# A change to a kernel

A Trainium2 kernel in Tile for eight cores. Each change is traced through the code before it is run; then its result is given, and at the end why.

## The inputs

From the reference program:

~~~python
D_MODEL = 1024
BATCH = 1
SEQ = 1024
DEPTH = 1
GRID_W = 64
CTX_LEN = 256
RET_HEADS = 4
RET_DK = D_MODEL // RET_HEADS
RET_DV = 2 * RET_DK
RET_CHUNK = 128
DIFF_DH = 64
DIFF_HEADS = D_MODEL // (2 * DIFF_DH)
DIFF_BLOCK = 128
D_FF = ((8 * D_MODEL // 3 + 127) // 128) * 128
CONV_W = 3
ROPE_BASE = 10000.0
LN_EPS = 1e-5
RET_Q = RET_HEADS * RET_DK
RET_V = RET_HEADS * RET_DV
DIFF_QK = DIFF_HEADS * 2 * DIFF_DH
DIFF_V = DIFF_HEADS * 2 * DIFF_DH
IN_SIZES = (RET_Q, RET_Q, RET_V, RET_V, DIFF_QK, DIFF_QK, DIFF_V, D_MODEL, D_MODEL)
N_IN = 2 * RET_Q + 2 * RET_V + 2 * DIFF_QK + DIFF_V + 2 * D_MODEL
kernel_name = 'hybrid_retention_diffattn_dit_layer'
_drawn_inputs = setup_float32
def setup_float32(seed: int = 0) -> dict:
    key = jax.random.key(0)
    ks = jax.random.split(key, 24)
    L, D = DEPTH, D_MODEL
    beta = (8.0 * DEPTH) ** -0.25
    def nrm(k, shape, scale):
        return scale * jax.random.normal(k, shape, jnp.float32)
    gamma0 = 1.0 - 2.0 ** (-5.0 - np.arange(RET_HEADS, dtype=np.float32))
    logit0 = jnp.asarray(np.log(gamma0 / (1.0 - gamma0)), jnp.float32)
    return {
        'x': nrm(ks[0], (BATCH, SEQ, D), 1.0),
        'c': nrm(ks[1], (BATCH, D), 1.0),
        'ctx': nrm(ks[2], (BATCH, CTX_LEN, D), 1.0),
        'c_ctx': nrm(ks[3], (D,), 1.0),
        'ln_in_g': 1.0 + nrm(ks[4], (D,), 0.02),
        'ln_in_b': nrm(ks[5], (D,), 0.02),
        'w_mod': nrm(ks[6], (L, D, 6 * D), 0.5 * D ** -0.5),
        'b_mod': nrm(ks[7], (L, 6 * D), 0.02),
        'w_in': nrm(ks[8], (L, D, N_IN), D ** -0.5),
        'b_gate': nrm(ks[9], (L, 2 * D), 0.02),
        'ret_decay_logit': logit0 + nrm(ks[10], (L, 2, RET_HEADS), 0.1),
        'diff_lambda': nrm(ks[11], (L, 4, DIFF_DH), 0.1),
        'diff_subln_g': 1.0 + nrm(ks[12], (L, 2 * DIFF_DH), 0.02),
        'w_ret_out': nrm(ks[13], (L, RET_V, D), RET_V ** -0.5),
        'w_diff_out': nrm(ks[14], (L, DIFF_V, D), DIFF_V ** -0.5),
        'w_o': nrm(ks[15], (L, D, D), beta * D ** -0.5),
        'ln1_g': 1.0 + nrm(ks[16], (L, D), 0.02),
        'ln1_b': nrm(ks[17], (L, D), 0.02),
        'w_up': nrm(ks[18], (L, D, 2 * D_FF), D ** -0.5),
        'conv_w': nrm(ks[19], (L, CONV_W, D_FF), CONV_W ** -0.5),
        'conv_b': nrm(ks[20], (L, D_FF), 0.02),
        'w_down': nrm(ks[21], (L, D_FF, D), beta * D_FF ** -0.5),
        'ln2_g': 1.0 + nrm(ks[22], (L, D), 0.02),
        'ln2_b': nrm(ks[23], (L, D), 0.02),
    }
def setup_float32(seed=0):
    import zlib
    import numpy as np
    out = dict(_drawn_inputs(seed))
    spreads = {}
    factors = {'ctx': 4.415,
     'c_ctx': 3.025,
     'ln_in_g': 2.85,
     'b_mod': 4.496,
     'b_gate': 49.618,
     'ret_decay_logit': 26.12,
     'diff_lambda': 8.0,
     'diff_subln_g': 64.0,
     'ln1_g': 7.673,
     'ln1_b': 7.745,
     'conv_b': 24.853,
     'ln2_g': 7.934,
     'ln2_b': 8.21,
     'ln_in_b': 5.235}
    for name, (base, spread) in spreads.items():
        noise = np.random.default_rng([zlib.crc32(name.encode()), seed]).standard_normal(out[name].shape)
        drawn = base * np.exp(spread * noise) if base else spread * noise
        out[name] = jnp.asarray(drawn.astype(out[name].dtype))
    for name, factor in factors.items():
        out[name] = (out[name] * factor).astype(out[name].dtype)
    return out
def setup_inputs():
    return {k: jnp.asarray(v).astype(jnp.bfloat16) for k, v in setup_float32(0).items()}
~~~

## The kernel

This version passes the check below. Parts that the changes do not touch are left out, as marked.

~~~python
import numpy as np
import ml_dtypes
from contextlib import ExitStack
import concourse.bass as bass
from concourse.libnrt import get_dma_mask_from_physical, logical_to_physical_core_id
from concourse.replica_groups import CoreAddress
from concourse import mybir
BF = mybir.dt.bfloat16
F32 = mybir.dt.float32
F32R = mybir.dt.float32r
F16 = mybir.dt.float16
AF = mybir.ActivationFunctionType
OP = mybir.AluOpType
AX = mybir.AxisListType.X
EPS = 1e-5
ALPHA = 2.0 ** 0.25
GROUP = [list(range(8))]
OFF_QR, OFF_KR, OFF_VR, OFF_GR = 0, 1024, 2048, 4096
OFF_QD, OFF_KD, OFF_VD, OFF_GATE = 6144, 7168, 8192, 9216
NFF = 22
NW = 8
NW2 = 8
C_COSR, C_SINR = 0, 1024
C_WV = 2048
C_QF, C_QB = 2052, 2308
C_DP, C_DN = 2564, 3076
C_END = 3588
def input_shard_spec():
    m = ("core_a", "core_b", "hbm")
    return {"x": (None, m, None), "ctx": (None, m, None)}
def _axial(head_dim):
    half = head_dim // 2
    inv = (10000.0 ** (-(np.arange(0, half, 2, dtype=np.float32) / half))).astype(np.float32)
    row = np.repeat(np.arange(16, dtype=np.float32), 64)
    col = np.tile(np.arange(64, dtype=np.float32), 16)
    return np.concatenate([row[:, None] * inv, col[:, None] * inv], axis=-1)
# ... lines 37 to 52 left out
def _table_d():
    ad = np.tile(_axial(64).T, (4, 1))
    return np.concatenate([np.cos(ad), np.sin(ad)], axis=1).astype(np.float16)
def _table_i():
    t = np.zeros((128, 256), np.float32)
    t[:, 0:128] = np.eye(128)
    for p in range(128):
        if p % 64 < 32:
            t[p + 32, 128 + p] = -1.0
        else:
            t[p - 32, 128 + p] = 1.0
    return t
def _route(arm, r):
    me = logical_to_physical_core_id(arm.logical, arm.node_id_4)
    to = logical_to_physical_core_id(arm.logical - arm.logical % 8 + r, arm.node_id_4)
    a = CoreAddress.from_physical(to)
    return a.pnc, a.rid, get_dma_mask_from_physical(me, to)
def kernel(tc, ins, outs):
    nc = tc.nc
    out = outs[0]
    V, S, G, T, SP = nc.vector, nc.scalar, nc.gpsimd, nc.tensor, nc.sync
# ... lines 74 to 87 left out
    with ExitStack() as es:
# ... lines 89 to 91 left out
        def B(name, dt=F32):
            return pp.tile([128, 512 if dt == F32 else 1024], dt, name=name, tag="B", bufs=8)
        def W(name, dt=BF):
            return wp.tile([128, 4096 if dt in (BF, F16) else 2048], dt, name=name, tag="W")
        def const(shape, dt, name):
            return cp.tile(shape, dt, name=name)
        def kv(ap, k=8):
            return ap.rearrange("p (k n) -> p k n", k=k)
        def rows(ap):
            return ap.rearrange("(n f) -> n f", f=128)
        def sync(a, b):
            tc.add_manual_dep(a.ins, b.ins.name, mybir.DependencyInfo(mybir.DependencyClass.Sync, mybir.DependencyReason.DATA), reason="pace")
        def after(a, b):
            tc.add_manual_dep(a.ins, b.ins.name, mybir.DependencyInfo(mybir.DependencyClass.NoSync, mybir.DependencyReason.DATA), reason="order")
        chain, gate = [], []
        def ld(o_, i_, depth=2):
            d = SP.dma_start(out=o_, in_=i_)
            if len(chain) >= depth:
                sync(d, chain[-depth])
            elif gate:
                sync(d, gate[0])
            chain.append(d)
            return d
# ... lines 115 to 117 left out
        tp = sEarly.enter_context(tc.sbuf_pool(name="tmp", bufs=2))
        def at(shape, dt, name):
            return ap_.tile(shape, dt, name=name)
        def et(shape, dt, name):
            return ep.tile(shape, dt, name=name)
# ... lines 123 to 126 left out
        identf = ep.tile([128, 256], F32, name="identf", tag="pt", bufs=10)
        SP.dma_start(out=identf[:], in_=tab_i[:, :])
        vecA = const([16, 128], BF, "vecA")
        S.dma_start(out=vecA[0:8, :], in_=rows(ins["c"][0]))
        S.dma_start(out=vecA[8:16, :], in_=rows(ins["c_ctx"][:]))
        lg = const([128, 2], BF, "lg")
        S.dma_start(out=lg[:], in_=ins["ret_decay_logit"][0][:, bass.ds(hd, 1)].rearrange("a b -> b a").partition_broadcast(128).rearrange("p b a -> p (b a)"))
# ... lines 134 to 141 left out
        for nm, ap, n in [("lig", ins["ln_in_g"][:], 8),
                          ("lib", ins["ln_in_b"][:], 8), ("bmod", ins["b_mod"][0], 48),
                          ("l1g", ins["ln1_g"][0], 8), ("l1b", ins["ln1_b"][0], 8)]:
# ... lines 145 to 148 left out
        ident = const([128, 128], BF, "ident")
# ... lines 150 to 157 left out
        HK = [(0, 3), (3, 6), (6, 8)]
# ... lines 159 to 164 left out
        G.memset(mhalf[:], -0.5)
        def rsqrt(dst, src, n, scale=None, np_=128):
            tmp = const([128, n], F32, "rs_" + dst.name)
            if scale is None:
                V.tensor_scalar(out=tmp[0:np_, :], in0=src, scalar1=EPS, scalar2=None, op0=OP.add)
            else:
                V.tensor_scalar(out=tmp[0:np_, :], in0=src, scalar1=scale, scalar2=EPS, op0=OP.mult, op1=OP.add)
            return G.tensor_tensor(out=dst[0:np_, :], in0=tmp[0:np_, :], in1=mhalf[0:np_, 0:n], op=OP.pow)
        mv = const([128, 2, 2], F32, "mv")
        xrow = const([128, 1024], F16, "xrow")
        crow = ep.tile([32, 1024], F16, name="crow", tag="pt", bufs=10)
        def ln_stats(a, src, np_):
            st = const([128, 2, 6], F32, "st%d" % a)
            bn = [V.bn_stats(st[0:np_, i, :], src[:, i * 512:(i + 1) * 512]) for i in range(2)]
            aggr = V.bn_aggr(mv[0:np_, a, :], st[0:np_].rearrange("p a b -> p (a b)"))
            rs = const([128, 1], F32, "rs0_%d" % a)
            return bn, aggr, rsqrt(rs, mv[0:np_, a, 1:2], 1, np_=np_), rs
# ... lines 182 to 190 left out
        ps = B("colps", BF)
# ... lines 192 to 196 left out
        V.tensor_scalar(out=ch[:], in0=colA[:], scalar1=0.5, scalar2=None, op0=OP.mult)
# ... lines 198 to 202 left out
        V.tensor_tensor(out=cond[:, :, 2:4].rearrange("p k s -> p s k"), in0=condf[:].rearrange("p (s k) -> p s k", s=2),
                        in1=cond[:, :, 0:2].rearrange("p k s -> p s k"), op=OP.subtract)
# ... lines 205 to 215 left out
        ps = B("modps")
# ... lines 217 to 224 left out
        V.tensor_scalar(out=crow[:], in0=cown, scalar1=mv[0:32, 1, 0:1], scalar2=rsc[0:32, :], op0=OP.subtract, op1=OP.mult)
        ps = B("psc", F16)
# ... lines 227 to 237 left out
        V.tensor_scalar(out=la[:], in0=lgf[:], scalar1=-1.0, scalar2=None, op0=OP.mult)
        V.tensor_tensor(out=lb_[:], in0=lgf[:], in1=la[:], op=OP.min)
        after(S.activation(le[:], lb_[:], AF.Exp), xca)
        S.activation(ll[:], le[:], AF.Ln, bias=1.0)
        V.tensor_scalar(out=lm[:], in0=lgf[:], scalar1=0.0, scalar2=None, op0=OP.min)
        V.tensor_tensor(out=ld_[:], in0=lm[:], in1=ll[:], op=OP.subtract)
        col1 = const([128, 80], F32, "col1")
        ps = B("colps", BF)
        T.transpose(ps[:, 0:80], vec1[:], ident[0:80, 0:80])
        V.tensor_copy(col1[:], ps[:, 0:80])
        def c1(nm):
            return col1[:, pos1[nm][0]:pos1[nm][1]]
        hT = at([128, 8, 1024], BF, "hT")
        hcT = at([128, 8, 256], BF, "hcT")
        qaug = [et([128, 1024], BF, "qaug%d" % c) for c in range(2)]
        kaug = [et([128, 1280], BF, "kaug%d" % c) for c in range(2)]
        bm = c1("bmod")
        GB = const([128, 2, 2, 8], F32, "GB")
        mdone = []
        cc0 = tc.collective(replica_groups=GROUP, shared_outs=[mod1r[:], hct] + hxt, sems=5)
        with cc0 as cc:
            incs = []
# ... lines 260 to 263 left out
            incc = cc.remote_dma_broadcast_einops(hct, cT16[:].rearrange("p k t -> p (k t)"), remote_sem=cc.sems[4], repeat="R p f -> S p R f")
            cc.wait_inc(cc.sems[3], incm, acquire=[mod1r[:]])
            m1 = mod1r[:].rearrange("p r (b s) -> p s (r b)", s=2)
            for s in range(2):
# ... lines 268 to 275 left out
            for i, (a, b) in enumerate(HK):
                cc.wait_inc(cc.sems[i], incs[i], acquire=[hxt[i]])
                hv = hxt[i].rearrange("p r (k t) -> p r k t", t=128)
                for k in range(a, b):
                    mdone.append(V.tensor_scalar(out=hT[:, k, :].rearrange("p (r t) -> p r t", r=8), in0=hv[:, :, k - a, :], scalar1=GB[:, 0, 0, k:k + 1], scalar2=GB[:, 0, 1, k:k + 1], op0=OP.mult, op1=OP.add))
            cc.wait_inc(cc.sems[4], incc, acquire=[hct])
            hv = hct.rearrange("p r (k t) -> p r k t", t=32)
            for k in range(8):
# ... lines 284 to 298 left out
        for nm, ap, n in [("bg", ins["b_gate"][0], 16), ("cb", ins["conv_b"][0], 22),
                          ("cw0", ins["conv_w"][0][0], 22), ("cw1", ins["conv_w"][0][1], 22),
                          ("cw2", ins["conv_w"][0][2], 22), ("sub", ins["diff_subln_g"][0], 1)]:
# ... lines 302 to 308 left out
        ld(wrv, w_in[:, :, bass.ds(par * (OFF_KR - OFF_QR) + hd * 256 + OFF_QR, 256)])
        ld(tabc, tab_r[:, 0:2048])
        tabr = ep.tile([128, 1024], BF, name="tabr", tag="pt", bufs=10)
        tabm = ep.tile([128, 1024], BF, name="tabm", tag="pt", bufs=10)
        SP.dma_start(out=tabr[:, 0:516], in_=tab_r[:, C_WV:C_DP])
        SP.dma_start(out=tabm[:], in_=tab_r[:, C_DP:C_END])
        wgate = []
        for i in range(3):
            w = W("wgate%d" % i)
            ld(kv(w[:]), w_in[:, :, OFF_GATE + i * 512:OFF_GATE + (i + 1) * 512])
            wgate.append(kv(w[:]))
        wm2 = W("wm2")
        wm2v = kv(wm2[:])
# ... lines 322 to 325 left out
        def hx(k, h):
            return hT[:, k, h * 512:(h + 1) * 512]
        def hc(k):
            return hcT[:, k, :]
        def htok(k, tt):
            return hT[:, k, tt * 128:(tt + 1) * 128] if tt < 8 else hcT[:, k, (tt - 8) * 128:(tt - 7) * 128]
        late = []
        vaug = et([128, 10, 129], BF, "vaug")
        late.append(G.memset(qaug[0][64:128, :], 0.0))
        late.append(G.memset(kaug[0][64:128, :], 0.0))
        late.append(G.memset(kaug[0][64:65, :], 1.0))
        late.append(G.memset(qaug[1][0:64, :], 0.0))
        late.append(G.memset(kaug[1][0:64, :], 0.0))
        late.append(G.memset(kaug[1][0:1, :], 1.0))
        late.append(G.memset(vaug[:, :, 128:129], 1.0))
        vr = at([128, 10, 256], BF, "vr")
        QK = at([128, 2, 2, 1280], BF, "QK")
# ... lines 343 to 348 left out
        oA = at([128, 8, 128], BF, "oA")
        yA = at([128, 8, 256], BF, "yA")
        ysA = at([128, 8, 6], F32, "ysA")
        ysT_ = const([128, 8, 6], F32, "ystR")
        sgA = at([128, 8, 256], BF, "sgA")
        oR = const([128, 8, 128], BF, "oR")
        wdif, wret, wo = [], [], []
        for lst, src, n, nm in [(wdif, w_dif, 2, "wdif"), (wret, w_ret, 4, "wret")]:
            for i in range(n):
                w = W("%s%d" % (nm, i))
                ld(w[:].rearrange("p (k n) -> p k n", k=4), src[:, i * 4:(i + 1) * 4, :])
                lst.append(w)
        ysR = W("ysR")
        V.memset(ysR[:, 0:1], 0.0)
        yR = ysR[:, 0:2048].rearrange("p (r f) -> p r f", r=8)
        sgR = ysR[:, 2048:4096].rearrange("p (r f) -> p r f", r=8)
# ... lines 365 to 367 left out
        def qk_mm(i, k):
            which, h = grp[i]
            T.matmul(qkps[i][:], wqkd[:, k, which * 128:(which + 1) * 128], hx(k, h), start=(k == 0), stop=(k == 7))
        rlast_ = []
        def rope_mul(i):
            which, h = grp[i]
            ab = []
            for o in range(2):
                t = tp.tile([128, 512], F32R, name="ropeab", tag="rf", bufs=4)
                V.tensor_tensor(out=t[:], in0=qkps[i][:], in1=tabd[:, o * 1024 + h * 512:o * 1024 + h * 512 + 512], op=OP.mult)
                ab.append(t)
            return ab
        def rope_dif(i, ab):
            which, h = grp[i]
            dstt = (qaug, kaug)[which]
            sl = slice(h * 512, h * 512 + 512)
            ps2 = B("rotps")
            T.matmul(ps2[:], identr[:], ab[0][:], start=True, stop=False)
            T.matmul(ps2[:], rotf[:], ab[1][:], start=False, stop=True)
            for c in range(2):
                pr = slice(c * 64, c * 64 + 64)
                rlast_.append(S.copy(dstt[c][pr, sl], ps2[pr, :]))
# ... lines 390 to 392 left out
        prev = None
# ... lines 394 to 406 left out
        def pull(t):
            while queue and t > 0:
                c, f = queue.pop(0)
                f()
                t -= c
        def u_v(tt):
            ps = B("vps")
            for k in range(8):
                T.matmul(ps[:, 0:384], htok(k, tt), wvv[:, k, :], start=(k == 0), stop=(k == 7))
            S.copy(vaug[:, tt, 0:128], ps[:, 0:128])
            S.copy(vr[:, tt, :], ps[:, 128:384])
        tg = const([128, 16, 128], BF, "tg")
        bgh = const([128, 16], F32, "bgh")
        def u_tg(ct):
            ps = B("gtps")
            wv_ = wgate[ct // 4]
            for k in range(8):
                T.matmul(ps[:, 0:128], wv_[:, k, (ct % 4) * 128:(ct % 4 + 1) * 128], hown[:, k, :], start=(k == 0), stop=(k == 7))
            S.activation(tg[:, ct, :], ps[:, 0:128], AF.Tanh, scale=0.5, bias=bgh[:, ct:ct + 1])
        def u_gr(tt):
            ps = B("gps")
            for k in range(8):
                T.matmul(ps[:, 0:256], htok(k, tt), wgv[:, k, :], start=(k == 0), stop=(k == 7))
            th = tp.tile([128, 256], BF, name="th")
            S.activation(th[:], ps[:, 0:256], AF.Tanh, scale=0.5)
            V.scalar_tensor_tensor(out=sgA[:, tt, :], in0=th[:], scalar=1.0, in1=ps[:, 0:256], op0=OP.add, op1=OP.mult)
        rraw = {}
        def own(j, sl):
            return QK[:, bass.ds(par, 1), j, sl].rearrange("p a f -> p (a f)")
        def u_qr(h, j):
# ... lines 437 to 440 left out
            raw = tp.tile([128, 512], BF, name="rraw%d" % j, tag="rt", bufs=5)
            V.tensor_scalar(out=raw[:], in0=ps[:], scalar1=0.25, scalar2=None, op0=OP.mult)
            rraw[j] = raw
            if j == 1:
                cos = tabc[:, C_COSR + h * 512:C_COSR + h * 512 + 512]
                sin = tabc[:, C_SINR + h * 512:C_SINR + h * 512 + 512]
                for j in range(2):
                    e = V if j == 0 else G
                    t1 = tp.tile([128, 512], BF, name="rt1%d" % j, tag="rt", bufs=5)
                    t2 = tp.tile([128, 512], BF, name="rt2%d" % j, tag="rt", bufs=5)
# ... lines 451 to 453 left out
        def u_kc(j):
            ps = B("kcps2")
            for k in range(8):
                T.matmul(ps[:, 0:256], wrv[:, k, j * 128:(j + 1) * 128], hc(k), start=(k == 0), stop=(k == 7))
            S.activation(own(j, slice(1024, 1280)), ps[:, 0:256], AF.Copy, scale=0.25)
        def swap_qk():
            with tc.collective(replica_groups=GROUP, shared_outs=[QK[:]], sems=1, stream="qk") as cc:
                for arm in tc.SwitchCoreId([mybir.EngineType.Pool], n=128):
                    rank = arm.logical % 8
                    pnc, rid, mask = _route(arm, rank ^ 1)
                    half = QK[:, rank % 2]
                    cc.remote_dma(half, half, remote_sem=cc.sems[0], pid=pnc, routing_id=rid, dma_engine_mask=mask)
                    cc.wait_inc(cc.sems[0], bin(mask).count("1"), acquire=[QK[:]])
        knat = at([128, 10, 256], BF, "knat")
        def u_kn(tt):
            ps = B("knps", BF)
            for j in range(2):
                T.transpose(ps[:, j * 128:(j + 1) * 128], kT[:, j, tt * 128:(tt + 1) * 128], ident[:])
            V.tensor_copy(knat[:, tt, :], ps[:, 0:256])
# ... lines 473 to 479 left out
        col2 = const([128, 105], F32, "col2")
        def c2(nm):
            return col2[:, pos2[nm][0]:pos2[nm][1]]
        lq = const([128, 2, 64], F32, "lq")
# ... lines 484 to 491 left out
        def small_params():
            ps = B("colps", BF)
            T.transpose(ps[:, 0:105], vec2[:], ident[0:105, 0:105])
            V.tensor_copy(col2[:], ps[:, 0:105])
            V.tensor_scalar(out=bgh[:], in0=c2("bg"), scalar1=0.5, scalar2=None, op0=OP.mult)
            after(V.tensor_tensor(out=lq[:], in0=dl[:, 0:4:2, :], in1=dl[:, 1:4:2, :], op=OP.mult), mdone[-1])
            V.tensor_reduce(ls[:], lq[:], axis=AX, op=OP.add)
            S.activation(lex[:], ls[:], AF.Exp)
            V.tensor_tensor(out=nlam[:], in0=lex[:, 1:2], in1=lex[:, 0:1], op=OP.subtract)
            V.tensor_scalar(out=nlam[:], in0=nlam[:], scalar1=-0.2, scalar2=None, op0=OP.add)
            V.tensor_scalar(out=sub8[:], in0=c2("sub"), scalar1=0.8, scalar2=None, op0=OP.mult)
        def decays():
            rlast = rlast_[-1]
            for s in range(2):
                after(S.activation(wvd[:, s * 2:s * 2 + 2], tabr[:, s * 2:s * 2 + 2], AF.Exp, scale=ld_[:, s:s + 1]), rlast)
                after(S.activation(qdec[:, s, :], tabr[:, 4 + s * 256:4 + (s + 1) * 256], AF.Exp, scale=ld_[:, s:s + 1]), rlast)
            after(S.activation(gC[:], ld_[:], AF.Exp, scale=256.0), rlast)
            mk1 = tp.tile([128, 512], BF, name="mk1", tag="rt", bufs=5)
            mk2 = tp.tile([128, 512], BF, name="mk2", tag="rt", bufs=5)
            after(S.activation(mk1[:], tabm[:, 0:512], AF.Exp, scale=ld_[:, 0:1]), rlast)
            after(S.activation(mk2[:], tabm[:, 512:1024], AF.Exp, scale=ld_[:, 1:2]), rlast)
            after(V.tensor_tensor(out=mk[:], in0=mk1[:], in1=mk2[:], op=OP.mult), mdone[-1])
            for r_ in range(2):
                d_ = mk[:, r_ * 384:r_ * 384 + 128]
                after(V.tensor_tensor(out=d_, in0=d_, in1=ident[:], op=OP.add), mdone[-1])
        def mx_unit(qt):
            for j in range(2):
                pss = []
                for c in range(2):
                    pr = slice(c * 64, c * 64 + 64)
                    ps = B("mxps")
                    T.matmul(ps[:], qaug[c][pr, qt * 128:(qt + 1) * 128], kaug[c][pr, j * 512:(j + 1) * 512], start=True, stop=True)
                    pss.append(ps)
                for c in range(2):
                    V.tensor_reduce(nmx[:, c, qt, j:j + 1], pss[c][:], axis=AX, op=OP.max, negate=True)
        def mx_ctx(q0):
            pss = []
            for c in range(2):
                ps = B("mxps")
                pss.append(ps)
            for j in range(2):
                for c in range(2):
                    pr = slice(c * 64, c * 64 + 64)
                    T.matmul(pss[c][:, j * 256:(j + 1) * 256], qaug[c][pr, (q0 + j) * 128:(q0 + j + 1) * 128], kaug[c][pr, 1024:1280], start=True, stop=True)
            for c in range(2):
                V.tensor_reduce(nmx[:, c, q0:q0 + 2, 2:3], pss[c][:].rearrange("p (a b) -> p a b", a=2), axis=AX, op=OP.max, negate=True)
        def mx_fin(half, mid):
            hs = slice(half * 4, half * 4 + 4)
            for c, colp in [(0, 64), (1, 0)]:
                V.tensor_reduce(Mz[:, hs, colp:colp + 1], nmx[:, c, hs, :], axis=AX, op=OP.min)
            mid()
            ps = B("mzps", BF)
            for j in range(4):
                T.transpose(ps[:, j * 128:(j + 1) * 128], Mz[:, half * 4 + j, :], ident[:])
            sl = slice(half * 512, half * 512 + 512)
            V.tensor_copy(qaug[0][64:65, sl], ps[64:65, 0:512])
            V.tensor_copy(qaug[1][0:1, sl], ps[0:1, 0:512])
        ssq = at([128, 8], F32, "ssq")
        P = {}
        def sc_unit(half, kt):
            sl = slice(half * 512, half * 512 + 512)
            pt = ep.tile([128, 2, 512], BF, name="pt", tag="pt", bufs=10)
            for c in range(2):
                ps = B("scps")
                T.matmul(ps[:], kaug[c][:, kt * 128:(kt + 1) * 128], qaug[c][:, sl], start=True, stop=True)
                S.activation(pt[:, c, :], ps[:], AF.Exp, scale=0.125)
            P[half, kt] = pt
        osb = {}
        def pv_unit(half, j):
            qt = half * 4 + j
            if j == 0:
                osb[half] = tp.tile([128, 4, 128], F32, name="osb", bufs=1)
            ob = osb[half]
            ps = B("pvps")
            pv = ps[:].rearrange("p (c f) -> p c f", c=2)
            for c in range(2):
                for kt in range(10):
                    T.matmul(pv[:, c, 0:129], P[half, kt][:, c, j * 128:(j + 1) * 128], vaug[:, kt, :], start=(kt == 0), stop=(kt == 9))
            rc = tp.tile([128, 2], F32, name="rc")
            V.reciprocal(rc[:], pv[:, :, 128])
            rl = tp.tile([128, 1], F32, name="rl")
            V.tensor_tensor(out=rl[:], in0=rc[:, 1:2], in1=nlam[:], op=OP.mult)
            o1 = tp.tile([128, 128], F32, name="o1")
            V.tensor_scalar(out=o1[:], in0=pv[:, 1, 0:128], scalar1=rl[:], scalar2=None, op0=OP.mult)
            V.scalar_tensor_tensor(out=ob[:, j, :], in0=pv[:, 0, 0:128], scalar=rc[:, 0:1], in1=o1[:], op0=OP.mult, op1=OP.add)
            sq = tp.tile([128, 128], BF, name="sq")
            S.activation(sq[:], ob[:, j, :], AF.Square, accum_out=ssq[:, qt:qt + 1])
        rss = {}
        def o_rs(half):
            rss[half] = const([128, 4], F32, "rso%d" % half)
            rsqrt(rss[half], ssq[:, half * 4:half * 4 + 4], 4, scale=1.0 / 128)
        def o_fin(half):
            rs = rss[half]
            ps = B("otps", BF)
            for j in range(4):
                on = tp.tile([128, 128], BF, name="on")
                V.tensor_scalar(out=on[:], in0=osb[half][:, j, :], scalar1=rs[:, j:j + 1], scalar2=None, op0=OP.mult)
                T.transpose(ps[:, j * 128:(j + 1) * 128], on[:], ident[:])
            V.tensor_scalar(out=oA[:, half * 4:half * 4 + 4, :].rearrange("p a b -> p (a b)"), in0=ps[:, 0:512], scalar1=sub8[:], scalar2=None, op0=OP.mult)
        Sb = [[None] * 4 for _ in range(2)]
        S32 = [tp.tile([128, 512], F32, name="S32_%d" % s, tag="rf", bufs=4) for s in range(2)]
        def st_unit(i, s):
# ... lines 594 to 597 left out
            for r_ in range(2):
                vt = tp.tile([128, 256], BF, name="vt%d" % r_)
# ... lines 600 to 612 left out
        def am_unit(n):
            ps = B("aps")
            for kt in range(2):
                for j in range(2):
                    T.matmul(ps[:, kt * 256:(kt + 1) * 256], kT[:, j, n * 256 + kt * 128:n * 256 + (kt + 1) * 128], qT[:, j, n * 256:(n + 1) * 256], start=(j == 0), stop=(j == 1))
            am = tp.tile([128, 512], BF, name="am", bufs=2)
            V.tensor_tensor(out=am[:], in0=ps[:], in1=mk[:], op=OP.mult)
            qf = tp.tile([128, 2, 2, 256], BF, name="qf", bufs=2)
            for s_ in range(2):
                for j in range(2):
                    V.tensor_tensor(out=qf[:, s_, j, :], in0=qT[:, j, n * 256:(n + 1) * 256], in1=qdec[:, s_, :], op=OP.mult)
            ams[n], qfs[n] = am, qf
        def y_unit(n):
            am, qf = ams[n], qfs[n]
            py = B("yps")
            for r_ in range(2):
                o = py[:, r_ * 256:(r_ + 1) * 256]
                for kt in range(2):
                    T.matmul(o, am[:, kt * 256 + r_ * 128:kt * 256 + (r_ + 1) * 128], vr[:, n * 2 + kt, :], start=(kt == 0), stop=False)
                for s in range(2):
                    for j in range(2):
                        T.matmul(o, qf[:, s, j, r_ * 128:(r_ + 1) * 128], Sb[s][n][:, j * 256:(j + 1) * 256], start=False, stop=(s == 1 and j == 1))
            S.copy(yA[:, n * 2:n * 2 + 2, :].rearrange("p a b -> p (a b)"), py[:])
            for r_ in range(2):
                V.bn_stats(ysA[:, n * 2 + r_, :], py[:, r_ * 256:(r_ + 1) * 256])
        mm = const([128, 32], F32, "mm")
        growt = [const([128, 1024], BF, "grow%d" % i) for i in range(2)]
        ones = const([128, 128], BF, "ones")
        late.append(V.memset(ones[:], 1.0))
        after(late[-1], mdone[-1])
        def u_mm():
            m2 = mod2r[:].rearrange("p r b -> p (r b)")
            V.tensor_tensor(out=mm[:], in0=m2, in1=bm[:, 16:48], op=OP.add)
        def u_grow(gi, half):
            lo, sc_ = ((0, 0.5), (24, 1.0))[gi]
            ps = B("growps")
            dgs = []
            for j in range(4):
                dg = tp.tile([128, 128], BF, name="dg", bufs=2)
                V.tensor_scalar(out=dg[:], in0=ident[:], scalar1=mm[:, lo + half * 4 + j:lo + half * 4 + j + 1], scalar2=sc_, op0=OP.mult, op1=OP.mult)
                dgs.append(dg)
            for j in range(4):
                T.matmul(ps[:, j * 128:(j + 1) * 128], ones[:], dgs[j][:], start=True, stop=True)
            S.copy(growt[gi][:, half * 512:(half + 1) * 512], ps[:])
        small_params()
        for qt in range(4):
            mx_unit(qt)
            pull(1.6)
        for q0 in range(0, 4, 2):
# ... lines 662 to 664 left out
        ps = B("mod2ps")
# ... lines 666 to 669 left out
        with tc.collective(replica_groups=GROUP, shared_outs=[mod2r[:]], sems=1) as cc:
            inc = cc.remote_dma_broadcast_einops(mod2r[:], mod2[:], remote_sem=cc.sems[0], repeat="R p f -> S p R f")
            cc.wait_inc(cc.sems[0], inc, acquire=[mod2r[:]])
        queue += qr_units
        for kt in range(10):
# ... lines 675 to 681 left out
        def early_pv():
            pv_unit(0, 0)
            pv_unit(0, 1)
# ... lines 685 to 690 left out
        u_mm()
        queue += tg_units
        o_rs(0)
        decays()
        for kt in range(10):
            sc_unit(1, kt)
            pull(1.0)
            if kt == 2:
                o_fin(0)
            if kt >= 6:
                u_grow((kt - 6) // 2, kt % 2)
        pull(100)
        queue += gr_units[:4]
        for tt in (8, 9):
# ... lines 705 to 721 left out
        with tc.collective(replica_groups=GROUP, shared_outs=[oR[:], ysR[:], ysT_[:]], sems=4, stream="a2a") as cc:
# ... lines 723 to 727 left out
            gate1 = G.memset(dummy[:], 0.0)
            after(gate1, cc.last_trigger)
            queue += gr_units[4:]
            am_unit(3)
            pull(2.0)
            y_unit(2)
            pull(100)
            i2 = cc.remote_dma_broadcast_einops(sgR, sgA[:], remote_sem=cc.sems[1], rearrange="R p S f -> S p R f")
            y_unit(3)
            i4 = cc.remote_dma_broadcast_einops(ysT_[:], ysA[:], remote_sem=cc.sems[3], rearrange="R p S f -> S p R f")
            i3 = cc.remote_dma_broadcast_einops(yR, yA[:], remote_sem=cc.sems[2], rearrange="R p S f -> S p R f")
            cc.wait_inc(cc.sems[0], i1, acquire=[oR[:]])
            gate2 = G.tensor_copy(dummy[:], oR[:, 0, 0:1])
            cc.wait_inc(cc.sems[1], i2, acquire=[sgR])
            cc.wait_inc(cc.sems[3], i4, acquire=[ysT_[:]])
            cc.wait_inc(cc.sems[2], i3, acquire=[yR])
        sEarly.close()
        wp2 = es.enter_context(tc.sbuf_pool(name="wring2", bufs=1, reuse_waits="tile"))
        tk = es.enter_context(tc.sbuf_pool(name="tok", bufs=1, reuse_waits="tile"))
        order = ["E0", "E1", "E2", "E3", "E4", "E5", "E6"] + (["E7"] if NW2 == 8 else []) + ["W"] * 7 + ["E0", "E1", "W", "E2", "E3", "E4", "E5", "E6"]
        def W2(name):
            t = order.pop(0)
            if t == "W":
                return wp.tile([128, 4096], BF, name=name, tag="W")
            return wp2.tile([128, 4096], BF, name=name, tag=t)
# ... lines 753 to 756 left out
        def tt_(shape, dt, name, bufs=1):
            return tk.tile(shape, dt, name=name, bufs=bufs)
        rowt = {}
        def load_rows(nms):
            for nm in nms:
                ap = ins[nm][:] if nm.startswith("ln_in") else ins[nm][0]
                rowt[nm] = tt_([128, 1024], BF, "row_" + nm)
                sync(SP.dma_start(out=rowt[nm][:], in_=ap.partition_broadcast(128)), gate2)
        def upload(base, name):
            res = []
            for i in range(6):
# ... lines 768 to 773 left out
                if name == "wupg" and i == 1:
                    gate[:] = [gate2]
                    chain.clear()
                    load_rows(["ln_in_g", "ln_in_b"])
                ld(wv_, w_up[:, :, base + i * 512:base + i * 512 + n])
                res.append(wv_)
            return res
        wgt = upload(2816, "wupg")
        GB2 = const([128, 2, 8], F32, "GB2")
        sc2 = const([128, 8], F32, "sc2c")
        V.tensor_scalar(out=sc2[:], in0=mm[:, 16:24], scalar1=1.0, scalar2=None, op0=OP.add)
        V.tensor_tensor(out=GB2[:, 0, :], in0=c1("l1g"), in1=sc2[:], op=OP.mult)
        tb3 = const([128, 8], F32, "tb3")
        V.tensor_tensor(out=tb3[:], in0=c1("l1b"), in1=sc2[:], op=OP.mult)
        V.tensor_tensor(out=GB2[:, 1, :], in0=tb3[:], in1=mm[:, 8:16], op=OP.add)
        axr = tt_([128, 1024], BF, "axr")
        V.tensor_tensor(out=axr[:], in0=xrow[:], in1=rowt["ln_in_g"][:], op=OP.mult)
        V.tensor_tensor(out=axr[:], in0=axr[:], in1=rowt["ln_in_b"][:], op=OP.add)
        V.tensor_scalar(out=axr[:], in0=axr[:], scalar1=ALPHA, scalar2=None, op0=OP.mult)
        mvy = tt_([128, 4, 2], F32, "mvy")
        for h in range(4):
            V.bn_aggr(mvy[:, h, :], ysT_[:, 2 * h:2 * h + 2, :].rearrange("p a b -> p (a b)"))
        rsy = const([128, 4], F32, "rsy")
        rsqrt(rsy, mvy[:, :, 1], 4)
        for ct in range(8):
            ps = B("ydps")
            for k in range(8):
                T.matmul(ps[:, 0:128], wdif[k // 4][:, (k % 4) * 1024 + ct * 128:(k % 4) * 1024 + (ct + 1) * 128], oR[:, k, :], start=(k == 0), stop=(k == 7))
            V.scalar_tensor_tensor(out=tg[:, 8 + ct, :], in0=tg[:, 8 + ct, :], scalar=1.0, in1=ps[:, 0:128], op0=OP.add, op1=OP.mult)
        ysT = tt_([128, 16, 128], BF, "ysT")
        for h in range(4):
            ys = tt_([128, 512], BF, "ys", bufs=2)
            V.scalar_tensor_tensor(out=ys[:], in0=yR[:, 2 * h:2 * h + 2, :].rearrange("p a b -> p (a b)"), scalar=mvy[:, h, 0:1], in1=sgR[:, 2 * h:2 * h + 2, :].rearrange("p a b -> p (a b)"), op0=OP.subtract, op1=OP.mult)
            dg = tt_([128, 128], BF, "dgy", bufs=2)
            V.tensor_scalar(out=dg[:], in0=ident[:], scalar1=rsy[:, h:h + 1], scalar2=0.5, op0=OP.mult, op1=OP.mult)
            ps = B("ystps")
            for j in range(4):
# ... lines 811 to 813 left out
        for ct in range(8):
# ... lines 815 to 819 left out
            V.tensor_tensor(out=zT[:, ct, :], in0=z1[:], in1=tg[:, 8 + ct, :], op=OP.add)
        def res_ln(ps, cuts, grow, res, name):
            r1 = tt_([128, 1024], BF, "ln_r")
            stt = tt_([128, len(ps), 6], F32, name + "st")
            for i in range(len(ps)):
                sl = slice(cuts[i], cuts[i + 1])
                V.tensor_tensor(out=r1[:, sl], in0=ps[i][:, 0:cuts[i + 1] - cuts[i]], in1=grow[:, sl], op=OP.mult)
                V.tensor_tensor(out=r1[:, sl], in0=r1[:, sl], in1=res[:, sl], op=OP.add)
                V.bn_stats(stt[:, i, :], r1[:, sl])
            mvv = tt_([128, 2], F32, name + "mv")
            V.bn_aggr(mvv[:], stt[:].rearrange("p a b -> p (a b)"))
            rs = const([128, 1], F32, name + "rs")
            rsqrt(rs, mvv[:, 1:2], 1)
            return r1, mvv, rs
        cuts = [0, 512, 768, 1024]
        ps = [B("mixps%d" % i) for i in range(3)]
        mxl = None
        for i in range(3):
            for k in range(8):
                mi = T.matmul(ps[i][:, 0:cuts[i + 1] - cuts[i]], zT[:, k, :], wo[k // 4][:, (k % 4) * 1024 + cuts[i]:(k % 4) * 1024 + cuts[i + 1]], start=(k == 0), stop=(k == 7))
                if mxl is not None:
                    after(mi, mxl)
            mxl = mi
        r1, mv1, rs1 = res_ln(ps, cuts, growt[0], axr, "ln1")
        xc1 = tt_([128, 1024], BF, "xc1")
        for i in range(2):
            sl = slice(i * 512, (i + 1) * 512)
            V.tensor_scalar(out=xc1[:, sl], in0=r1[:, sl], scalar1=mv1[:, 0:1], scalar2=None, op0=OP.subtract)
        dg1 = tt_([128, 128], BF, "dg1")
        V.tensor_scalar(out=dg1[:], in0=ident[:], scalar1=rs1[:], scalar2=None, op0=OP.mult)
# ... lines 850 to 863 left out
        with tc.collective(replica_groups=GROUP, shared_outs=[edges[:]], sems=1) as cc:
            inc = cc.remote_dma_broadcast_einops(edges[:, 1:9, :], edge[:].rearrange("p k t -> p (k t)"), remote_sem=cc.sems[0], repeat="R p f -> S p R f")
            cc.wait_inc(cc.sems[0], inc, acquire=[edges[:]])
        ev = edges[:].rearrange("p s (k t) -> p s k t", t=2)
        V.tensor_copy(h2[:, :, 0:1], ev[:, bass.ds(pid, 1), :, 1:2].rearrange("p s k t -> p (s k) t"))
# ... lines 869 to 880 left out
        V.tensor_scalar(out=ax1[:], in0=xc1[:], scalar1=rs1[:], scalar2=ALPHA, op0=OP.mult, op1=OP.mult)
# ... lines 882 to 893 left out
        for g3 in range(8):
# ... lines 895 to 915 left out
            V.tensor_tensor(out=act[:, g3 * 3:g3 * 3 + n, :], in0=ge[:, 0:n, :], in1=gat[:, g3 * 3:g3 * 3 + n, :], op=OP.mult)
        V.tensor_tensor(out=ax1[:], in0=ax1[:], in1=rowt["ln1_g"][:], op=OP.mult)
        V.tensor_scalar(out=rowt["ln1_b"][:], in0=rowt["ln1_b"][:], scalar1=ALPHA, scalar2=None, op0=OP.mult)
        V.tensor_tensor(out=ax1[:], in0=ax1[:], in1=rowt["ln1_b"][:], op=OP.add)
        cuts = [0, 512, 768, 1024]
        ps = [B("dnps%d" % i) for i in range(3)]
        dnl = None
        for i in range(3):
            for t in range(NFF):
                dn = T.matmul(ps[i][:, 0:cuts[i + 1] - cuts[i]], act[:, t, :], wdn[t // 4][:, t % 4, cuts[i]:cuts[i + 1]], start=(t == 0), stop=(t == NFF - 1))
                if dnl is not None and (i == 2 or t >= 12):
                    after(dn, dnl)
            dnl = dn
        r2, mv2, rs2 = res_ln(ps, cuts, growt[1], ax1, "ln2")
        o = out[0].rearrange("(t p) d -> p t d", p=128)
        with tc.collective(replica_groups=GROUP, shared_outs=[e[:] for e in every], sems=2, stream="fin") as cc:
            prev = None
            for i in range(2):
                sl = slice(i * 512, (i + 1) * 512)
# ... lines 935 to 938 left out
                for arm in tc.SwitchCoreId([mybir.EngineType.Pool], n=128):
# ... lines 940 to 942 left out
                    if rank == 0:
                        n = 0
                        for r in range(8):
                            me = logical_to_physical_core_id(arm.logical + r, arm.node_id_4)
                            to = logical_to_physical_core_id(arm.logical, arm.node_id_4)
                            n += bin(get_dma_mask_from_physical(me, to)).count("1")
                        cc.wait_inc(cc.sems[i], n, acquire=[every[i][:]])
                    elif i == 1:
                        lt = cc.last_trigger
# ... lines 952 to 958 left out
~~~

## The check

Each version is built for the chip and then run in the instruction-level simulator with its race detector on. The run must end, and the outputs must be finite and agree with the reference within bounds. A version can fail by a data race, a semaphore race, a deadlock, NaN or inf, wrong values, a read of memory that it has not written, or a refusal by the build. The simulator fills memory that was never written with NaN and refuses most reads of bytes that still belong to an earlier tile. Tile gives a tile its slot at its first write; tiles of one tag take their slots in the order in which the code first writes them, while other ready work may be reordered; a deadlock over slots is found when the kernel is built.

## Change 1, to the kernel above

~~~diff
--- before.py
+++ after.py
@@ -249,6 +249,7 @@
             return col1[:, pos1[nm][0]:pos1[nm][1]]
         hT = at([128, 8, 1024], BF, "hT")
         hcT = at([128, 8, 256], BF, "hcT")
+        vaug = et([128, 10, 129], BF, "vaug")
         qaug = [et([128, 1024], BF, "qaug%d" % c) for c in range(2)]
         kaug = [et([128, 1280], BF, "kaug%d" % c) for c in range(2)]
         bm = c1("bmod")
@@ -312,6 +313,7 @@
         tabm = ep.tile([128, 1024], BF, name="tabm", tag="pt", bufs=10)
         SP.dma_start(out=tabr[:, 0:516], in_=tab_r[:, C_WV:C_DP])
         SP.dma_start(out=tabm[:], in_=tab_r[:, C_DP:C_END])
+        lnin = [const([128, 1024], BF, "lnin%d" % i) for i in range(2)]
         wgate = []
         for i in range(3):
             w = W("wgate%d" % i)
@@ -330,7 +332,6 @@
         def htok(k, tt):
             return hT[:, k, tt * 128:(tt + 1) * 128] if tt < 8 else hcT[:, k, (tt - 8) * 128:(tt - 7) * 128]
         late = []
-        vaug = et([128, 10, 129], BF, "vaug")
         late.append(G.memset(qaug[0][64:128, :], 0.0))
         late.append(G.memset(kaug[0][64:128, :], 0.0))
         late.append(G.memset(kaug[0][64:65, :], 1.0))
@@ -352,6 +353,8 @@
         ysT_ = const([128, 8, 6], F32, "ystR")
         sgA = at([128, 8, 256], BF, "sgA")
         oR = const([128, 8, 128], BF, "oR")
+        for t, nm in zip(lnin, ("ln_in_g", "ln_in_b")):
+            ld(t[:], ins[nm][:].partition_broadcast(128))
         wdif, wret, wo = [], [], []
         for lst, src, n, nm in [(wdif, w_dif, 2, "wdif"), (wret, w_ret, 4, "wret")]:
             for i in range(n):
@@ -548,13 +551,16 @@
             V.tensor_copy(qaug[1][0:1, sl], ps[0:1, 0:512])
         ssq = at([128, 8], F32, "ssq")
         P = {}
+        lastexp = {}
         def sc_unit(half, kt):
             sl = slice(half * 512, half * 512 + 512)
             pt = ep.tile([128, 2, 512], BF, name="pt", tag="pt", bufs=10)
             for c in range(2):
                 ps = B("scps")
                 T.matmul(ps[:], kaug[c][:, kt * 128:(kt + 1) * 128], qaug[c][:, sl], start=True, stop=True)
-                S.activation(pt[:, c, :], ps[:], AF.Exp, scale=0.125)
+                e_ = S.activation(pt[:, c, :], ps[:], AF.Exp, scale=0.125)
+            if kt == 9:
+                lastexp[half] = e_
             P[half, kt] = pt
         osb = {}
         def pv_unit(half, j):
@@ -624,37 +630,25 @@
             ams[n], qfs[n] = am, qf
         def y_unit(n):
             am, qf = ams[n], qfs[n]
-            py = B("yps")
             for r_ in range(2):
-                o = py[:, r_ * 256:(r_ + 1) * 256]
+                py = B("yps")
+                o = py[:, 0:256]
                 for kt in range(2):
                     T.matmul(o, am[:, kt * 256 + r_ * 128:kt * 256 + (r_ + 1) * 128], vr[:, n * 2 + kt, :], start=(kt == 0), stop=False)
                 for s in range(2):
                     for j in range(2):
                         T.matmul(o, qf[:, s, j, r_ * 128:(r_ + 1) * 128], Sb[s][n][:, j * 256:(j + 1) * 256], start=False, stop=(s == 1 and j == 1))
-            S.copy(yA[:, n * 2:n * 2 + 2, :].rearrange("p a b -> p (a b)"), py[:])
-            for r_ in range(2):
-                V.bn_stats(ysA[:, n * 2 + r_, :], py[:, r_ * 256:(r_ + 1) * 256])
+                S.copy(yA[:, n * 2 + r_, :], o)
+                V.bn_stats(ysA[:, n * 2 + r_, :], o)
         mm = const([128, 32], F32, "mm")
-        growt = [const([128, 1024], BF, "grow%d" % i) for i in range(2)]
         ones = const([128, 128], BF, "ones")
         late.append(V.memset(ones[:], 1.0))
         after(late[-1], mdone[-1])
         def u_mm():
             m2 = mod2r[:].rearrange("p r b -> p (r b)")
             V.tensor_tensor(out=mm[:], in0=m2, in1=bm[:, 16:48], op=OP.add)
-        def u_grow(gi, half):
-            lo, sc_ = ((0, 0.5), (24, 1.0))[gi]
-            ps = B("growps")
-            dgs = []
-            for j in range(4):
-                dg = tp.tile([128, 128], BF, name="dg", bufs=2)
-                V.tensor_scalar(out=dg[:], in0=ident[:], scalar1=mm[:, lo + half * 4 + j:lo + half * 4 + j + 1], scalar2=sc_, op0=OP.mult, op1=OP.mult)
-                dgs.append(dg)
-            for j in range(4):
-                T.matmul(ps[:, j * 128:(j + 1) * 128], ones[:], dgs[j][:], start=True, stop=True)
-            S.copy(growt[gi][:, half * 512:(half + 1) * 512], ps[:])
         small_params()
+        decays()
         for qt in range(4):
             mx_unit(qt)
             pull(1.6)
@@ -691,14 +685,11 @@
         u_mm()
         queue += tg_units
         o_rs(0)
-        decays()
         for kt in range(10):
             sc_unit(1, kt)
             pull(1.0)
             if kt == 2:
                 o_fin(0)
-            if kt >= 6:
-                u_grow((kt - 6) // 2, kt % 2)
         pull(100)
         queue += gr_units[:4]
         for tt in (8, 9):
@@ -731,20 +722,20 @@
             am_unit(3)
             pull(2.0)
             y_unit(2)
+            y_unit(3)
             pull(100)
-            i2 = cc.remote_dma_broadcast_einops(sgR, sgA[:], remote_sem=cc.sems[1], rearrange="R p S f -> S p R f")
-            y_unit(3)
             i4 = cc.remote_dma_broadcast_einops(ysT_[:], ysA[:], remote_sem=cc.sems[3], rearrange="R p S f -> S p R f")
             i3 = cc.remote_dma_broadcast_einops(yR, yA[:], remote_sem=cc.sems[2], rearrange="R p S f -> S p R f")
+            i2 = cc.remote_dma_broadcast_einops(sgR, sgA[:], remote_sem=cc.sems[1], rearrange="R p S f -> S p R f")
             cc.wait_inc(cc.sems[0], i1, acquire=[oR[:]])
             gate2 = G.tensor_copy(dummy[:], oR[:, 0, 0:1])
-            cc.wait_inc(cc.sems[1], i2, acquire=[sgR])
             cc.wait_inc(cc.sems[3], i4, acquire=[ysT_[:]])
             cc.wait_inc(cc.sems[2], i3, acquire=[yR])
+            cc.wait_inc(cc.sems[1], i2, acquire=[sgR])
         sEarly.close()
         wp2 = es.enter_context(tc.sbuf_pool(name="wring2", bufs=1, reuse_waits="tile"))
         tk = es.enter_context(tc.sbuf_pool(name="tok", bufs=1, reuse_waits="tile"))
-        order = ["E0", "E1", "E2", "E3", "E4", "E5", "E6"] + (["E7"] if NW2 == 8 else []) + ["W"] * 7 + ["E0", "E1", "W", "E2", "E3", "E4", "E5", "E6"]
+        order = ["E3", "E0", "E1", "E2", "E4", "E5", "E6", "E7"] + ["W"] * 7 + ["E3", "E0", "W", "E1", "E2", "E4", "E5", "E6"]
         def W2(name):
             t = order.pop(0)
             if t == "W":
@@ -774,7 +765,6 @@
                 if name == "wupg" and i == 1:
                     gate[:] = [gate2]
                     chain.clear()
-                    load_rows(["ln_in_g", "ln_in_b"])
                 ld(wv_, w_up[:, :, base + i * 512:base + i * 512 + n])
                 res.append(wv_)
             return res
@@ -786,20 +776,35 @@
         tb3 = const([128, 8], F32, "tb3")
         V.tensor_tensor(out=tb3[:], in0=c1("l1b"), in1=sc2[:], op=OP.mult)
         V.tensor_tensor(out=GB2[:, 1, :], in0=tb3[:], in1=mm[:, 8:16], op=OP.add)
-        axr = tt_([128, 1024], BF, "axr")
-        V.tensor_tensor(out=axr[:], in0=xrow[:], in1=rowt["ln_in_g"][:], op=OP.mult)
-        V.tensor_tensor(out=axr[:], in0=axr[:], in1=rowt["ln_in_b"][:], op=OP.add)
+        axr = lnin[0]
+        after(V.tensor_tensor(out=axr[:], in0=xrow[:], in1=lnin[0][:], op=OP.mult), lastexp[0])
+        V.tensor_tensor(out=axr[:], in0=axr[:], in1=lnin[1][:], op=OP.add)
         V.tensor_scalar(out=axr[:], in0=axr[:], scalar1=ALPHA, scalar2=None, op0=OP.mult)
         mvy = tt_([128, 4, 2], F32, "mvy")
         for h in range(4):
             V.bn_aggr(mvy[:, h, :], ysT_[:, 2 * h:2 * h + 2, :].rearrange("p a b -> p (a b)"))
         rsy = const([128, 4], F32, "rsy")
         rsqrt(rsy, mvy[:, :, 1], 4)
+        growt, dgs = [], []
+        for gi in range(2):
+            lo, sc_ = ((0, 0.5), (24, 1.0))[gi]
+            growt.append(tt_([128, 1024], BF, "grow%d" % gi))
+            dgs.append(tt_([128, 8, 128], BF, "dg%d" % gi))
+            for j in range(8):
+                V.tensor_scalar(out=dgs[gi][:, j, :], in0=ident[:], scalar1=mm[:, lo + j:lo + j + 1], scalar2=sc_, op0=OP.mult, op1=OP.mult)
+        def u_grow(gi, prev):
+            for half in range(2):
+                ps = B("growps")
+                for j in range(4):
+                    g_ = T.matmul(ps[:, j * 128:(j + 1) * 128], ones[:], dgs[gi][:, half * 4 + j, :], start=True, stop=True)
+                    after(g_, prev)
+                S.copy(growt[gi][:, half * 512:(half + 1) * 512], ps[:])
         for ct in range(8):
             ps = B("ydps")
             for k in range(8):
-                T.matmul(ps[:, 0:128], wdif[k // 4][:, (k % 4) * 1024 + ct * 128:(k % 4) * 1024 + (ct + 1) * 128], oR[:, k, :], start=(k == 0), stop=(k == 7))
+                ydl = T.matmul(ps[:, 0:128], wdif[k // 4][:, (k % 4) * 1024 + ct * 128:(k % 4) * 1024 + (ct + 1) * 128], oR[:, k, :], start=(k == 0), stop=(k == 7))
             V.scalar_tensor_tensor(out=tg[:, 8 + ct, :], in0=tg[:, 8 + ct, :], scalar=1.0, in1=ps[:, 0:128], op0=OP.add, op1=OP.mult)
+        u_grow(0, ydl)
         ysT = tt_([128, 16, 128], BF, "ysT")
         for h in range(4):
             ys = tt_([128, 512], BF, "ys", bufs=2)
@@ -831,15 +836,16 @@
             rs = const([128, 1], F32, name + "rs")
             rsqrt(rs, mvv[:, 1:2], 1)
             return r1, mvv, rs
-        cuts = [0, 512, 768, 1024]
-        ps = [B("mixps%d" % i) for i in range(3)]
+        cuts = [0, 256, 512, 768, 1024]
+        ps = [B("mixps%d" % i) for i in range(4)]
         mxl = None
-        for i in range(3):
+        for i in range(4):
             for k in range(8):
                 mi = T.matmul(ps[i][:, 0:cuts[i + 1] - cuts[i]], zT[:, k, :], wo[k // 4][:, (k % 4) * 1024 + cuts[i]:(k % 4) * 1024 + cuts[i + 1]], start=(k == 0), stop=(k == 7))
                 if mxl is not None:
                     after(mi, mxl)
             mxl = mi
+        u_grow(1, mxl)
         r1, mv1, rs1 = res_ln(ps, cuts, growt[0], axr, "ln1")
         xc1 = tt_([128, 1024], BF, "xc1")
         for i in range(2):
@@ -917,15 +923,15 @@
         V.tensor_tensor(out=ax1[:], in0=ax1[:], in1=rowt["ln1_g"][:], op=OP.mult)
         V.tensor_scalar(out=rowt["ln1_b"][:], in0=rowt["ln1_b"][:], scalar1=ALPHA, scalar2=None, op0=OP.mult)
         V.tensor_tensor(out=ax1[:], in0=ax1[:], in1=rowt["ln1_b"][:], op=OP.add)
-        cuts = [0, 512, 768, 1024]
+        cuts = [0, 512, 832, 1024]
         ps = [B("dnps%d" % i) for i in range(3)]
-        dnl = None
-        for i in range(3):
-            for t in range(NFF):
+        prev = None
+        for i, ts in [(1, range(0, 11)), (2, range(0, 11)), (0, range(NFF)), (1, range(11, NFF)), (2, range(11, NFF))]:
+            for t in ts:
                 dn = T.matmul(ps[i][:, 0:cuts[i + 1] - cuts[i]], act[:, t, :], wdn[t // 4][:, t % 4, cuts[i]:cuts[i + 1]], start=(t == 0), stop=(t == NFF - 1))
-                if dnl is not None and (i == 2 or t >= 12):
-                    after(dn, dnl)
-            dnl = dn
+                if prev is not None:
+                    after(dn, prev)
+            prev = dn
         r2, mv2, rs2 = res_ln(ps, cuts, growt[1], ax1, "ln2")
         o = out[0].rearrange("(t p) d -> p t d", p=128)
         with tc.collective(replica_groups=GROUP, shared_outs=[e[:] for e in every], sems=2, stream="fin") as cc:
~~~

### Trace

1. The hunks in order.
 - `vaug` is created earlier in `ep`, with the same shape.
 - `lnin` is two const tiles [128,1024] BF, loaded by `ld` before `wdif`.
 - `sc_unit` keeps the second Exp of kt 9 in `lastexp`.
 - `y_unit` takes one "B" bank per `r_`.
 - const `growt` and the old `u_grow` go, with tp tag "dg".
 - `decays()` moves up behind `small_params()`.
 - In the a2a block `y_unit(3)` moves ahead of `pull(100)`, and the sends become i4, i3, i2.
 - `order` is permuted over the E tags.
 - `load_rows(["ln_in_g", "ln_in_b"])` goes, and `axr` becomes `lnin[0]`.
 - New `growt` and `dgs` tiles are made in `tk`, with a new `u_grow`.
 - The mix uses four banks of 256 columns; the down projection uses widths 512, 320, 192 and a split order.

2. `vaug`: its first writer is still `late.append(G.memset(vaug[:, :, 128:129], 1.0))`, then `S.copy(vaug[:, tt, 0:128], ...)` for each token tile. A tile takes its slot at the first write, so the move changes placement at most. The reader `pv_unit` follows all of them.

3. `lnin`: is it written before it is read, under that name? `ld(t[:], ins[nm][:].partition_broadcast(128))` fills both whole tiles, in the order ln_in_g, ln_in_b. The DMA casts nothing, BF to BF, so the SP queue may carry it. The chain adds a sync to `chain[-2]`, an earlier DMA, so no cycle forms. The const tiles need no ring slot. No printed line still reads `rowt["ln_in_g"]`; the former reads use `lnin`.

4. `axr` in place: `out=axr[:], in0=xrow[:], in1=lnin[0][:]` has identical output and input patterns, and two SBUF inputs from partition 0. Element i is read before it is replaced. Next comes `+ lnin[1]`, then `* ALPHA`: the same arithmetic. `lastexp[0]` exists, because `sc_unit(0, 9)` runs in the first ten-trip loop. The NoSync edge goes from S to V; it asks for an order in the schedule, not for data, and the data edge from the load is separate. `axr` is read in `res_ln` for ln1 and nothing overwrites it between.

5. `decays()` earlier: are its inputs ready? `tabr` and `tabm` are loaded by SP long before; `ld_` is computed before `col1`. `rlast_[-1]` needs at least one `rope_dif` call; the loop at lines 394 to 406 is left out, but `mx_unit` directly after needs the rotated `qaug`, so those calls precede. `mk`, `qdec`, `wvd` and `gC` are created in left-out lines; their place is not visible. `mk1` and `mk2` take two of the five "rt" slots, and their only reader is the multiply into `mk`, whose explicit edge is on `mdone[-1]`. Tag "pt": `tabr` and `tabm` now have their readers before the first `pt` of `sc_unit`, so slot releases come sooner than the needs. That removes pressure instead of creating a cycle.

6. `y_unit`: trip r_=0 fills columns 0:256 of one bank with 2 + 4 matmuls, start at kt 0, stop at s=1, j=1. Trip r_=1 takes another bank. Could the groups disturb each other's written-bits? They are in separate banks now, so no. S.copy writes `yA[:, n*2+r_, :]`, [128,256] from [128,256]; V reads the same bank, and Tile orders same-bank pairs of engines. n=3, r_=1 gives index 7 of 8. Each bank is released by its own copy and stats, so eight slots cannot lock.

7. The a2a order: `y_unit(3)` needs `am_unit(3)`, printed above it, and `Sb[s][3]` from `st_unit`, partly left out. Between old and new place lies only `pull(100)`, over a queue to which the last printed addition is `gr_units[4:]`. i2 is still after that pull, so all eight `sgA` rows precede the send. i4 and i3 follow both y units. Can a wait be met by another send's increments? Each uses its own semaphore: sems[3] with i4, sems[2] with i3, sems[1] with i2, all pairs intact. No peer's trigger stands behind a printed `cc.wait_inc` of this block, since all sends precede the first one. `gate2` stays behind sems[0].

8. `order`: the mapping old→new is E0→E3, E1→E0, E2→E1, E3→E2, the rest unchanged. The second list E0,E1,W,E2,E3,E4,E5,E6 becomes E3,E0,W,E1,E2,E4,E5,E6, the same mapping. `NW2 == 8` held, so E7 was present already. Reuse pairs are identical, and only addresses can change. The tile-level reuse waits guard those; `upload` is partly left out.

9. New `dgs`: names are "dg0" and "dg1". Does "dg1" meet the existing `dg1 = tt_([128, 128], BF, "dg1")`? Same pool, so one tag with bufs=1 if the tag follows the name. The slot is sized to the larger, 2048 bytes. The first tile is written in the `gi` loop and last read by the `u_grow(1, mxl)` matmuls; the second tile is written later, after `rs1`. Those matmuls wait on `mxl`, `ones` and free banks, none of which needs the later `dg1`. So the later write waits and then proceeds: no deadlock and no stale read.

10. New `u_grow`: `mm` columns are lo+j: 0..7 for gi 0, 24..31 for gi 1, inside 32. The old code used `lo + half*4 + j`, the same columns. `ones` has its memset still. Four matmuls with start=True share one bank at disjoint columns; the Trainium skill's PSUM page says `first_mm` clears bits and not data, and none of these accumulates afterwards, so all 512 columns stand. S.copy fills both halves of `growt[gi]` before `res_ln` reads. `u_grow(0)` is ordered behind the last ydps matmul, an earlier T instruction. `u_grow(1)` comes while four mix banks are held: 4 + 2 = 6 of 8.

11. Mix: cuts 0,256,512,768,1024 with four tiles; `stt` becomes [128,4,6], every slot written, and equal counts. Operand slices match at 256 wide.

12. Down projection: first trips are i=1, t=0..10, start at t=0; then i=2, t=0..10; i=0, t=0..21; i=1, t=11..21, stop at 21; i=2 likewise. Each i covers 22 values once. Do the interleaved groups clear each other? `dnps0..2` are distinct tiles, hence distinct banks. First writes go 1, 2, 0, and slots follow that order. `wdn[t // 4]` has indices 0..5, each kept until its last read, as they were when three passes ran over them. Widths 512, 320, 192 sum to 1024, below the bank limit. The stats are of unequal counts; the bn_stats record's count handling is not in the Trainium skill, yet cuts 512/256/256 were already unequal and gave values inside the bounds, so counts are weighted.

13. Space: const gains 4096 and loses 4096 bytes. `tk` gains 4096 (growt) + 4096 (dgs) − 256 (shared dg1), and loses 2048 (`axr`) + 4096 (rows): about +1.8 KiB late. tp loses 512. The full total cannot be formed from the printed lines.

14. Weighing: no fault follows from any step. The riskiest new access is the shared "dg1" slot, closed by `u_grow(1, mxl)` standing before the second `dg1` write. Remaining risk lies in the late space and the left-out definitions used by the moved `decays()`. A pass is forecast.

Verdict before the run: it passes the check (chance of passing: 82 in 100).

### Result

The version passed the check.

## Why change 1 passed

A near version deadlocked:

~~~text
concourse.bass_interp.DeadlockException: Deadlock detected!
Tile pt_903 (needed by I-906, InstActivation from kernel.py::561) is waiting for a slot of tag 'pt' (without tag= or offset=, a tile's tag is its name) of pool 'early' (bufs=10); all of that tag's slots are held by pt_693, pt_711, pt_741, pt_758, pt_787, pt_805, pt_845, pt_863, tabm_333, tabr_332.
Tile wret1_374 (needed by I-375, InstDMACopy from kernel.py::108) is waiting for a slot of tag 'W' of pool 'wring' (bufs=8); all of that tag's slots are held by wdif0_368, wdif1_370, wgate0_338, wgate1_340, wgate2_342, wgate3_346, wgr_314, wret0_372.
[cut]
~~~

From that version to this one:

~~~diff
--- before.py
+++ after.py
@@ -505,5 +505,5 @@
             V.tensor_scalar(out=sub8[:], in0=c2("sub"), scalar1=0.8, scalar2=None, op0=OP.mult)
         def decays():
-            rlast = lastexp[0]
+            rlast = rlast_[-1]
             for s in range(2):
                 after(S.activation(wvd[:, s * 2:s * 2 + 2], tabr[:, s * 2:s * 2 + 2], AF.Exp, scale=ld_[:, s:s + 1]), rlast)
@@ -649,4 +649,5 @@
             V.tensor_tensor(out=mm[:], in0=m2, in1=bm[:, 16:48], op=OP.add)
         small_params()
+        decays()
         for qt in range(4):
             mx_unit(qt)
@@ -685,5 +686,4 @@
         queue += tg_units
         o_rs(0)
-        decays()
         for kt in range(10):
             sc_unit(1, kt)
~~~

The version holds because `decays()` runs straight after `small_params()` and its activations are ordered only behind `rlast_[-1]`, a rotation copy that needs no score tile. Those activations are the readers of `tabr` and `tabm`, which share tag "pt" (bufs=10) with the score tiles, so both slots can come free before the ring runs short.

The near version ordered them behind `lastexp[0]`, the Exp of `sc_unit(0, 9)`. Its message lists the ten holders: eight `pt` tiles plus `tabm_333` and `tabr_332`. The ninth score tile, `pt_903`, waits. The eight held tiles are read by `pv_unit(0, j)`, which needs all ten of `P[0, kt]`. The other two slots need the decay activations, which need `lastexp[0]`, which needs the tenth tile. That is a cycle.

The message names only the holders; that a tile keeps its slot until all its accessors are done is Tile's own rule, and the holders fit it. The `wret1_374` wait on ring "W" is likely a consequence. The kernel before the change also called `decays()` after the first score loop, but with `rlast_[-1]`: nothing held the readers behind the tenth tile, and other ready work may be reordered. Tile found the near version's cycle while building, so no program reached a chip.

The trace in hindsight. Step 5 decided it: it saw that `tabr` and `tabm` hold "pt" slots and that their readers now precede the score tiles. It did not work out the cycle that the near version shows, and step 14 ranked the shared "dg1" slot as the riskiest access instead.

Step 7 is false where it says "Between old and new place lies only `pull(100)`": the send `i2` on `sgR` stood there too. `y_unit` does not touch `sgA`, so the finding stands. Step 12 is loose where it calls the widths "below the bank limit": 512 fp32 columns fill a bank exactly, which is still allowed.

The message confirms the premise of step 9 that, without tag= or offset=, a tile's tag is its name. The pass settles the space doubt of step 13 and, for this run, the left-out definitions that steps 5, 7 and 8 rested on.

To carry over. When an ordering edge is put on the readers of a tile that shares a pool tag with later tiles, count the slots and check that the edge's source does not itself need a slot which those readers must free.
